# A change to a kernel

A Trainium2 kernel in Tile. Each change is traced through the code before it is run; then its result is given, and at the end why.

## The inputs

From the reference program:

~~~python
D_MODEL = 2048
BATCH = 1
SEQ = 256
DEPTH = 1
NSA_HEADS = 16
NSA_KV_GROUPS = 4
NSA_HEAD_DIM = 128
CMP_BLOCK = 32
CMP_STRIDE = 16
SLC_BLOCK = 64
SLC_TOP_N = 16
WINDOW = 512
WIN_Q_BLOCK = 128
SLC_Q_CHUNK = 32
RET_HEADS = 8
RET_KEY_DIM = 128
RET_VAL_DIM = 256
RET_CHUNK = 128
D_FF = 5632
N_ADA = 9
EPS = 1e-6
SEL_FORCE = 1e4
NSA_WIDTH = NSA_HEADS * NSA_HEAD_DIM
KV_WIDTH = NSA_KV_GROUPS * NSA_HEAD_DIM
RET_QK_WIDTH = RET_HEADS * RET_KEY_DIM
RET_V_WIDTH = RET_HEADS * RET_VAL_DIM
IN_SPLITS = (NSA_WIDTH, 6 * KV_WIDTH, 3 * NSA_HEADS, RET_QK_WIDTH, RET_QK_WIDTH, RET_V_WIDTH, RET_V_WIDTH, D_MODEL, D_MODEL)
N_IN = sum(IN_SPLITS)
kernel_name = 'hybrid_nsa_retention_macaron'
_drawn_inputs = setup_inputs
def setup_inputs(seed: int = 0) -> dict:
    key = jax.random.key(seed)
    ks = jax.random.split(key, 20)
    f32 = jnp.float32
    dh = NSA_HEAD_DIM
    def nrm(k, shape, fan_in):
        return jax.random.normal(k, shape, f32) * (fan_in ** -0.5)
    return {
        'x': jax.random.normal(ks[0], (BATCH, SEQ, D_MODEL), f32),
        'c': jax.random.normal(ks[1], (BATCH, D_MODEL), f32),
        'w_ada': 0.5 * nrm(ks[2], (DEPTH, D_MODEL, N_ADA * D_MODEL), D_MODEL),
        'b_ada': 0.01 * jax.random.normal(ks[3], (DEPTH, N_ADA * D_MODEL), f32),
        'g_norm': 1.0 + 0.02 * jax.random.normal(ks[4], (DEPTH, 3, D_MODEL), f32),
        'w_ffn_gate': nrm(ks[5], (DEPTH, 2, D_MODEL, D_FF), D_MODEL),
        'w_ffn_up': nrm(ks[6], (DEPTH, 2, D_MODEL, D_FF), D_MODEL),
        'w_ffn_down': nrm(ks[7], (DEPTH, 2, D_FF, D_MODEL), D_FF),
        'w_in': nrm(ks[8], (DEPTH, D_MODEL, N_IN), D_MODEL),
        'g_qk': 1.0 + 0.02 * jax.random.normal(ks[9], (DEPTH, 4, dh), f32),
        'cmp_pos': 0.02 * jax.random.normal(ks[10], (DEPTH, 2, CMP_BLOCK, dh), f32),
        'cmp_w1': nrm(ks[11], (DEPTH, 2, CMP_BLOCK * dh, dh), CMP_BLOCK * dh),
        'cmp_b1': 0.01 * jax.random.normal(ks[12], (DEPTH, 2, dh), f32),
        'cmp_w2': nrm(ks[13], (DEPTH, 2, dh, dh), dh),
        'ret_gn_gain': 1.0 + 0.02 * jax.random.normal(ks[14], (DEPTH, RET_HEADS, RET_VAL_DIM), f32),
        'w_proj_nsa': nrm(ks[15], (DEPTH, NSA_WIDTH, D_MODEL), NSA_WIDTH),
        'w_proj_ret': nrm(ks[16], (DEPTH, RET_V_WIDTH, D_MODEL), RET_V_WIDTH),
        'w_out': nrm(ks[17], (DEPTH, D_MODEL, D_MODEL), D_MODEL),
    }
def setup_inputs(seed=0):
    import zlib
    import numpy as np
    out = dict(_drawn_inputs(seed))
    spreads = {}
    factors = {'b_ada': 6.18,
     'g_norm': 8.0,
     'g_qk': 8.0,
     'cmp_pos': 8.0,
     'cmp_b1': 8.0,
     'ret_gn_gain': 8.0}
    for name, (base, spread) in spreads.items():
        noise = np.random.default_rng([zlib.crc32(name.encode()), seed]).standard_normal(out[name].shape)
        drawn = base * np.exp(spread * noise) if base else spread * noise
        out[name] = __import__('jax').numpy.asarray(drawn.astype(out[name].dtype))
    for name, factor in factors.items():
        out[name] = (out[name] * factor).astype(out[name].dtype)
    return out
~~~

## The kernel

This version passes the check below. Parts that the changes do not touch are left out, as marked.

~~~python
import math
from collections import deque
from contextlib import ExitStack
import numpy as np
import concourse.bass as bass
import concourse.tile as tile
from concourse import mybir
from concourse._compat import with_exitstack
F32 = mybir.dt.float32
F32R = mybir.dt.float32r
AF = mybir.ActivationFunctionType
ALU = mybir.AluOpType
AX = mybir.AxisListType
PSUM = bass.MemoryType.PSUM
P = 128
D = 2048
KT = D // P
S = 256
DFF = 5632
NCH = 512
EPS = 1e-6
TINY = float(np.finfo(np.float32).tiny)
HEADS, GROUPS, DH = 16, 4, 128
NCMP = (S - 32) // 16 + 1
RH, DK, DV = 8, 128, 256
O_KV, O_GL = 2048, 5120
O_QR, O_KR, O_VR, O_GR, O_GA, O_GB = 5168, 6192, 7216, 9264, 11312, 13360
RAW, PREP = 6, 3
SLOPES = [2.0 ** (-8.0 * (i + 1) / HEADS) for i in range(HEADS)]
C_ID, C_D, C_BC, C_MC, C_END = 0, 128, 384, 384 + 2 * HEADS * NCMP, 384 + 2 * HEADS * NCMP + 2 * NCMP
def constants():
    k = np.zeros((P, C_END), np.float64)
    k[:, C_ID:C_ID + P] = np.eye(P)
    q, j = np.arange(P)[:, None], np.arange(S)[None, :]
    dist = P + q - j
    k[:, C_D:C_D + S] = np.where(dist >= 0, dist, 1e32)
    t = np.arange(S).reshape(2, P).T[:, :, None]
    start = 16 * np.arange(NCMP)[None, None, :]
    valid = start + 31 <= t
    sl = np.array(SLOPES)[None, None, :, None]
    bias = -sl * (t - (start + 15.5))[:, :, None, :]
    k[:, C_BC:C_MC] = np.where(valid[:, :, None, :], bias, -1e30).reshape(P, -1)
    k[:, C_MC:C_END] = valid.reshape(P, -1)
    lg = np.log1p(-np.exp2(-5.0 - np.arange(RH)))
    diff = np.arange(S)[None, :] - np.arange(P)[:, None]
    dec = np.where(diff[:, None, :] >= 0, np.exp(lg[None, :, None] * np.maximum(diff, 0)[:, None, :]), 0.0)
    return k.astype(np.float32), (dec * DK ** -0.5).astype(np.float32)
@with_exitstack
def block_kernel(ctx: ExitStack, tc: tile.TileContext, I, konst, decay, out):
    nc = tc.nc
    x_d = I["x"][0]
    ctx.enter_context(tc.manual_schedule())
    cp = ctx.enter_context(tc.tile_pool(name="cp", bufs=1))
    wp = ctx.enter_context(tc.tile_pool(name="wp", bufs=PREP))
    ap_ = ctx.enter_context(tc.tile_pool(name="ap", bufs=9))
    tp = ctx.enter_context(tc.tile_pool(name="tp", bufs=2))
    sp = ctx.enter_context(tc.tile_pool(name="sp", bufs=3))
    pp = ctx.enter_context(tc.tile_pool(name="pp", bufs=4, space=PSUM))
    def act_hi(dt=F32R):
        return ap_.tile([P, 4, S], dt, tag="ahi", name="ahi")
    def act_lo(dt=F32R):
        return ap_.tile([P, 4, S], dt, tag="alo", name="alo")
    def t4(shape=(P, 2, NCH)):
        return tp.tile(list(shape), F32, tag="t4", name="t4", bufs=8)
    def t2(shape=(P, NCH)):
        return tp.tile(list(shape), F32, tag="t2", name="t2", bufs=6)
    def small(n, tag):
        return sp.tile([P, n], F32, tag=tag, name=tag)
    def mx(shape=(P, NCH)):
        return pp.tile(list(shape), F32, tag="mx", name="mx")
    def accb():
        return pp.tile([P, NCH], F32, tag="acc", name="accb")
    items, micro = [], deque()
    def weights(src, nk, n, fn):
        items.append(("w", src, nk, n, fn))
    def push(*fns):
        micro.extend(fns)
    def drain():
        while micro:
            f = micro.popleft()
            if f:
                f()
    def split(raw_ap, hi_ap, lo_ap):
        nc.scalar.activation(hi_ap, raw_ap, AF.Copy)
        nc.vector.tensor_tensor(lo_ap, raw_ap, hi_ap.bitcast(F32), op=ALU.subtract)
    def run():
        stream = [it for it in items if it[0] in "wa"]
        raws, split_, st = {}, {}, {"dma": 0, "prep": 0, "w": 0}
        def dma():
            i = st["dma"]
            _, src, nk, n, _ = stream[i]
            raw = wp.tile([P, 2 * NCH], F32, tag="raw", name="raw", bufs=RAW)
# ... lines 93 to 102 left out
        def prep():
            i = st["prep"]
            kind, _, nk, n, fn = stream[i]
            raw = raws.pop(i)
            if kind == "w":
                hi = wp.tile([P, 2 * NCH], F32R, tag="whi", name="whi")
                lo = wp.tile([P, 2 * NCH], F32R, tag="wlo", name="wlo")
                split(raw[:, :nk * n], hi[:, :nk * n], lo[:, :nk * n])
                split_[i] = (hi[:, :nk * n].rearrange("p (a n) -> p a n", a=nk),
                             lo[:, :nk * n].rearrange("p (a n) -> p a n", a=nk))
                st["w"] += 1
            else:
                fn(raw[:, :nk * n].rearrange("p (a n) -> p a n", a=nk))
            st["prep"] += 1
            if st["dma"] < len(stream):
                dma()
        for _ in range(RAW):
            dma()
        at, nw = 0, 0
        for it in items:
            if it[0] == "do":
                it[1]()
                continue
            while st["prep"] < len(stream) and (st["prep"] <= at or st["w"] < nw + PREP):
                if stream[st["prep"]][0] == "w" and st["w"] >= nw + PREP:
                    break
                prep()
            if it[0] == "w":
                it[4](*split_.pop(at))
                nw += 1
                if micro:
                    f = micro.popleft()
                    if f:
                        f()
            at += 1
        drain()
    def rows(src, kt, nk, c0, n):
        return src[kt * P:(kt + nk) * P, c0:c0 + n].rearrange("(a p) n -> p a n", p=P)
    def unit(ps, act, kts, nk, n, K, hi, lo):
        for a in range(nk):
            kt = kts + a
            for t in range(2):
                xh, xl = act(kt, t)
                o = ps[t][:, :n]
                nc.tensor.matmul(o, xh, hi[:, a, :], start=kt == 0, stop=False)
                nc.tensor.matmul(o, xh, lo[:, a, :], start=False, stop=False)
                nc.tensor.matmul(o, xl, hi[:, a, :], start=False, stop=kt == K - 1)
    def chunk(act, src, K, n, done, nk=2, banks=accb):
        ps = []
        def step(kt):
            def f(hi, lo):
                if kt == 0:
                    for _ in range(2):
                        ps.append(banks())
                unit(ps, act, kt, nk, n, K, hi, lo)
                if kt + nk == K:
                    done(ps)
            return f
        return [("w", src(kt, nk), nk, n, step(kt)) for kt in range(0, K, nk)]
    def acts(his, los):
        def f(kt, t):
            return his[kt // 4][:, kt % 4, t * P:(t + 1) * P], los[kt // 4][:, kt % 4, t * P:(t + 1) * P]
        return f
    kc = cp.tile([P, C_END], F32, name="kc")
    nc.sync.dma_start(kc, konst)
    ident = kc[:, C_ID:C_ID + P]
    dist = kc[:, C_D:C_D + S]
    bias_c = kc[:, C_BC:C_MC].rearrange("p (t h c) -> p t h c", t=2, h=HEADS)
    mask_c = kc[:, C_MC:C_END].rearrange("p (t c) -> p t c", t=2)
    r1 = t2([P, P])
    r2 = t2([P, P])
    nc.sync.dma_start(r1[0:16], I["c"].rearrange("b (k p) -> (b k) p", p=P))
    x = cp.tile([P, 2, D], F32, name="x")
    for t in range(2):
        nc.sync.dma_start(x[:, t], x_d[t * P:(t + 1) * P, :])
    nc.sync.dma_start(r1[16:64], I["g_norm"][0].rearrange("i (k p) -> (i k) p", p=P))
    nc.sync.dma_start(r1[64:128], I["cmp_pos"][0].rearrange("i j p -> (i j) p"))
    b_rows = I["b_ada"].rearrange("b (i k p) -> (b i k) p", k=KT, p=P)
    nc.vector.memset(r2, 0.0)
    for i in range(3):
        nc.sync.dma_start(r2[32 * i:32 * i + 32], b_rows[48 * i:48 * i + 32])
    nc.sync.dma_start(r2[96:100], I["g_qk"][0])
    nc.sync.dma_start(r2[100:102], I["cmp_b1"][0])
    nc.sync.dma_start(r2[102:118], I["ret_gn_gain"][0].rearrange("h (a p) -> (h a) p", p=P))
    w2 = cp.tile([P, 2, DH], F32, name="w2")
    nc.sync.dma_start(w2, I["cmp_w2"][0].rearrange("i e f -> e i f"))
    ones = cp.tile([P, P], F32, name="ones")
    nc.vector.memset(ones, 1.0)
    mhalf = cp.tile([P, 8], F32, name="mhalf")
    nc.vector.memset(mhalf, -0.5)
    cols = cp.tile([P, 2 * P], F32, name="cols")
    for i, r in enumerate((r1, r2)):
        ps = mx([P, P])
        nc.tensor.transpose(ps, r, ident)
        nc.vector.tensor_copy(cols[:, i * P:(i + 1) * P], ps)
    cond = cp.tile([P, KT], F32, name="cond")
    nc.scalar.activation(cond, cols[:, 0:16], AF.Silu)
    g_norm = cols[:, 16:64].rearrange("p (i k) -> p i k", i=3)
    pos = cols[:, 64:128].rearrange("p (i j) -> p i j", i=2)
    b_col = cols[:, 128:224].rearrange("p (i k) -> p i k", i=6)
    g_qk = cols[:, 224:228]
    b1 = cols[:, 228:230]
    gain = cols[:, 230:246]
    gq = cp.tile([P, 1], F32, name="gq")
    nc.vector.tensor_scalar(gq, g_qk[:, 0:1], DH ** -0.5, None, op0=ALU.mult)
    mod = cp.tile([P, 2, KT], F32, name="mod")
    gates = cp.tile([P, 2, 48], F32, name="gates")
    ss = cp.tile([P, 2, 4], F32, name="ss")
    gt = cp.tile([P, D], F32, name="gt")
    def rsqrt_mean(o, ssq, n):
        w = o.shape[-1]
        nc.gpsimd.tensor_scalar(o, ssq, 1.0 / n, EPS, op0=ALU.mult, op1=ALU.add)
        nc.gpsimd.tensor_tensor(o, o, mhalf[:, :w], op=ALU.pow)
    def ada(i, n, done):
        box = []
        def step(kt):
            def f(raw):
                if kt == 0:
                    box.append(cp.tile([P, NCH], F32, tag="aacc", name="aacc", bufs=2))
                for a in range(2):
                    k = cond[:, kt + a:kt + a + 1]
                    if kt + a == 0:
                        nc.vector.tensor_scalar(box[0], raw[:, a], k, None, op0=ALU.mult)
                    else:
                        nc.vector.scalar_tensor_tensor(box[0], raw[:, a], k, box[0], op0=ALU.mult, op1=ALU.add)
            return f
        its = [("a", rows(I["w_ada"][0], kt, 2, i * D + n * NCH, NCH), 2, NCH, step(kt)) for kt in range(0, KT, 2)]
        return its + [("do", lambda: done(box[0]))]
    def ada_cols(i, n):
        lay, scale = divmod(i, 3)
        def done(acc):
            ps = mx([P, NCH])
            for k in range(4):
                nc.tensor.matmul(ps[:, k:k + 1], acc[:, k * P:(k + 1) * P], ones[:, 0:1], start=True, stop=True)
            o = mod[:, scale, 4 * n:4 * n + 4]
            nc.vector.tensor_tensor(o, ps[:, 0:4], b_col[:, 2 * lay + scale, 4 * n:4 * n + 4], op=ALU.add)
            if scale:
                nc.vector.scalar_tensor_tensor(o, o, 1.0, g_norm[:, lay, 4 * n:4 * n + 4], op0=ALU.add, op1=ALU.mult)
        return ada(i, n, done)
    def ada_gate(i, n, factor):
        br = []
        def load():
            br.append(t2([P, NCH]))
            c0 = i * D + n * NCH
            nc.sync.dma_start(br[0][0:1, :], I["b_ada"][0:1, c0:c0 + NCH])
        def done(acc):
            ps = mx()
            nc.tensor.matmul(ps, ones, acc, start=True, stop=False)
            nc.tensor.matmul(ps, ones[0:1, :], br[0][0:1, :], start=False, stop=True)
            nc.scalar.activation(gt[:, n * NCH:(n + 1) * NCH], ps, AF.Copy, scale=factor)
        return [("do", load)] + ada(i, n, done)
    def interleave(main, fill, units):
        o, k, w = [], 0, 0
        nf = sum(f[0] == "a" for f in fill)
        given = 0
        for it in main:
            o.append(it)
            if it[0] == "w":
                w += 1
                while k < len(fill) and (given < nf * w / units or fill[k][0] == "do"):
                    given += fill[k][0] == "a"
                    o.append(fill[k])
                    k += 1
        return o + fill[k:]
    def square(t, n):
        j = t2()
        nc.scalar.activation(j, x[:, t, n * NCH:(n + 1) * NCH], AF.Square, accum_out=ss[:, t, n:n + 1])
    def rstd_x():
        r = small(2, "rx")
        nc.vector.tensor_reduce(r, ss, axis=AX.X, op=ALU.add)
        rsqrt_mean(r, r, D)
        return r
    def modulate(src, n, lay, his, los):
        h32 = t4([P, 4, S])
        for k in range(4):
            kt = 4 * n + k
            nc.vector.tensor_scalar(h32[:, k], src(k), mod[:, 1, kt:kt + 1], mod[:, 0, kt:kt + 1],
                                    op0=ALU.mult, op1=ALU.add)
        hi = act_hi()
        lo = act_lo()
        split(h32, hi, lo)
        his.append(hi)
        los.append(lo)
    def x_transposed(r, n):
        xs = t4()
        for t in range(2):
            nc.vector.tensor_scalar(xs[:, t], x[:, t, n * NCH:(n + 1) * NCH], r[:, t:t + 1], None, op0=ALU.mult)
        return to_banks(lambda t, k: xs[:, t, k * P:(k + 1) * P])
    def to_banks(src):
        banks = []
        for b in range(2):
            ps = mx([P, 2, S])
            for a in range(2):
                for t in range(2):
                    nc.tensor.transpose(ps[:, a, t * P:(t + 1) * P], src(t, 2 * b + a), ident)
            banks.append(ps)
        return banks
    def norm(lay, his, los):
        r = rstd_x()
        for n in range(4):
            banks = x_transposed(r, n)
            modulate(lambda k: banks[k // 2][:, k % 2], n, lay, his, los)
    def split_banks(banks, hi, lo, scale=None):
        for b, ps in enumerate(banks):
            h = hi[:, 2 * b:2 * b + 2]
            nc.scalar.activation(h, ps, AF.Copy)
            nc.vector.tensor_tensor(lo[:, 2 * b:2 * b + 2], ps, h.bitcast(F32), op=ALU.subtract)
    def add_x(ps, n, last):
        for t in range(2):
            y = t2()
            nc.vector.tensor_tensor(y, ps[t], gt[:, n * NCH:(n + 1) * NCH], op=ALU.mult)
            xs = x[:, t, n * NCH:(n + 1) * NCH]
            nc.gpsimd.tensor_tensor(xs, xs, y, op=ALU.add)
            if last:
                last(t, n)
    def ffn(l, his, los, last, first=None):
        act = acts(his, los)
        wg, wu, wd = (I[k][0, l] for k in ("w_ffn_gate", "w_ffn_up", "w_ffn_down"))
        sg, shi, slo = {}, {}, {}
        def src(w, c):
            return lambda kt, nk: rows(w, kt, nk, c * NCH, NCH)
        def gate_done(c):
            def f(ps):
                sg[c] = t4()
                for t in range(2):
                    nc.scalar.activation(sg[c][:, t], ps[t], AF.Silu)
            return f
        def up_done(c):
            def f(ps):
                g = sg.pop(c)
                for t in range(2):
                    nc.vector.tensor_tensor(g[:, t], ps[t], g[:, t], op=ALU.mult)
                def tr():
                    shi[c] = act_hi()
                    slo[c] = act_lo()
                    banks = to_banks(lambda t, k: g[:, t, k * P:(k + 1) * P])
                    split_banks(banks, shi[c], slo[c])
                push(None, tr)
            return f
        def pair(c):
            g = [] if first and c < 1 else chunk(act, src(wg, c), KT, NCH, gate_done(c))
            u = chunk(act, src(wu, c), KT, NCH, up_done(c))
            return g, u
        its = []
        groups = ((0, 1, 2, 3), (4, 5, 6, 7), (8, 9, 10))
        if first:
            g0 = chunk(act, src(wg, 0), KT, NCH, gate_done(0))
            u0 = chunk(act, src(wu, 0), KT, NCH, up_done(0))
            g1 = chunk(act, src(wg, 1), KT, NCH, gate_done(1), banks=mx)
            for j in range(4):
                its += first(j)
                for q in (g0, u0, g1):
                    its += q[2 * j:2 * j + 2]
        for gi, group in enumerate(groups):
            for c in group:
                if not (first and c < 2):
                    its += chunk(act, src(wg, c), KT, NCH, gate_done(c))
                if not (first and c < 1):
                    its += chunk(act, src(wu, c), KT, NCH, up_done(c))
            for n in range(4):
                def dact(kt, t, group=group):
                    c = group[kt // 4]
                    return (shi[c][:, kt % 4, t * P:(t + 1) * P], slo[c][:, kt % 4, t * P:(t + 1) * P])
                def ddone(ps, n=n, fin=last if gi == 2 else None):
                    add_x(ps, n, fin)
                k0 = group[0] * 4
                its += chunk(dact, lambda kt, nk, k0=k0, n=n: rows(wd, k0 + kt, nk, n * NCH, NCH),
                             4 * len(group), NCH, ddone)
        return its
    for t in range(2):
        for n in range(4):
            square(t, n)
    xT = cp.tile([P, KT, S], F32, tag="big", name="xT")
    r = rstd_x()
    for n in range(4):
        banks = x_transposed(r, n)
        for b in range(2):
            nc.scalar.activation(xT[:, 4 * n + 2 * b:4 * n + 2 * b + 2], banks[b], AF.Copy)
    h1, l1 = [], []
    def first(j):
        def mk():
            modulate(lambda k: xT[:, 4 * j + k], j, 0, h1, l1)
        return ada_cols(1, j) + ada_cols(0, j) + [("do", mk)]
    f1 = ffn(0, h1, l1, square, first)
    head, w = [], 0
    while w < 24:
        head.append(f1.pop(0))
        w += head[-1][0] == "w"
    items.extend(head)
    fill = [it for n in range(4) for it in ada_gate(2, n, 0.5)]
    body = f1[:48 + 8]
    items.extend(interleave(f1[:40], fill, 40))
    fill = [it for i in (3, 4) for n in range(4) for it in ada_cols(i, n)]
    items.extend(interleave(f1[40:], fill, len(f1) - 44))
    u_hi, u_lo = [], []
    w1 = [[], []]
    for i in range(2):
        def ld(i=i):
            for b in range(4):
                w = act_hi(F32) if i == 0 else act_lo(F32)
                w = w.rearrange("p a s -> p (a s)").rearrange("p (j e) -> p j e", e=DH)
                nc.sync.dma_start(w, I["cmp_w1"][0, i, b * 8 * P:(b + 1) * 8 * P, :].rearrange("(j p) e -> p j e", p=P))
                w1[i].append(w)
        at = len(items) - 10 - 8 * i
        items.insert(at, ("do", ld))
    items.append(("do", lambda: (drain(), norm(1, u_hi, u_lo))))
    u = acts(u_hi, u_lo)
    win = I["w_in"][0]
    mix = []
    def in_chunk(c0, n, done, nk=2):
        return chunk(u, lambda kt, k: rows(win, kt, k, c0, n), KT, n, done, nk)
    def seg_chunk(c0, width, s, g, n, done):
        def src(kt, nk):
            v = win[kt * P:(kt + nk) * P, c0:c0 + width * s].rearrange("(a p) (s w) -> p a s w", p=P, s=s)
            return v[:, :, :, g * n:(g + 1) * n]
        return chunk(u, src, KT, s * n, done)
    def evac(ps, func=AF.Copy):
        o = t4()
        for t in range(2):
            nc.scalar.activation(o[:, t], ps[t], func)
        return o
    kcT = cp.tile([P, GROUPS * NCMP], F32, name="kcT")
    vc = cp.tile([P, GROUPS, DH], F32, name="vc")
    def compress(i):
        def done(ps):
            z = evac(ps)
            box = {}
            def tr():
                zT = t4([P, 4, S])
                banks = to_banks(lambda t, k: z[:, t, k * P:(k + 1) * P])
                for b in range(2):
                    nc.vector.tensor_copy(zT[:, 2 * b:2 * b + 2], banks[b])
                zp = []
                for h in range(2):
                    zz = t4([P, GROUPS, NCMP, 16])
                    src = bass.AP(tensor=zT.tensor, offset=zT.offset + 16 * h,
                                  ap=[list(zT.ap[0]), [S, GROUPS], [16, NCMP], [1, 16]])
                    pb = pos[:, i, 16 * h:16 * h + 16][:, None, None, :].to_broadcast([P, GROUPS, NCMP, 16])
                    nc.vector.tensor_tensor(zz, src, pb, op=ALU.add)
                    zp.append(zz)
                box["zp"] = zp
            def first_layer(b):
                def f():
                    if b == 0:
                        box["ps"] = mx()
                    for jj in range(8):
                        j = 8 * b + jj
                        nc.tensor.matmul(box["ps"][:, :60], w1[i][b][:, jj, :],
                                         box["zp"][j // 16][:, :, :, j % 16], start=j == 0, stop=j == 31)
                    if b == 3:
                        g = small(60, "g60")
                        nc.scalar.activation(g, box["ps"][:, :60], AF.Gelu_apprx_tanh, bias=b1[:, i:i + 1])
                        box["g"] = g
                return f
            def second_layer():
                g = box["g"]
                ps2 = mx()
                if i == 1:
                    for k in range(GROUPS):
                        nc.tensor.matmul(ps2[0:NCMP, k * DH:(k + 1) * DH], g[:, k * NCMP:(k + 1) * NCMP],
                                         w2[:, 1, :], start=True, stop=True)
                    nc.vector.tensor_copy(vc[0:NCMP], ps2[0:NCMP, :].rearrange("p (g d) -> p g d", g=GROUPS))
                    return
                nc.tensor.matmul(ps2[0:60, :DH], g, w2[:, 0, :], start=True, stop=True)
                kn = t2([P, DH])
                junk = t2([P, DH])
                sc = small(1, "s1")
                nc.vector.tensor_copy(kn[0:60], ps2[0:60, :DH])
                nc.vector.scalar_tensor_tensor(junk[0:60], kn[0:60], 1.0, kn[0:60], op0=ALU.mult, op1=ALU.mult,
                                               accum_out=sc[0:60])
                nc.gpsimd.tensor_scalar(sc[0:60], sc[0:60], 1.0 / DH, EPS, op0=ALU.mult, op1=ALU.add)
                nc.gpsimd.tensor_tensor(sc[0:60], sc[0:60], mhalf[0:60, 0:1], op=ALU.pow)
                nc.vector.tensor_scalar(kn[0:60], kn[0:60], sc[0:60], None, op0=ALU.mult)
                box["kn"] = kn
            def to_kcT():
                ps3 = mx()
                nc.tensor.transpose(ps3[:, :60], box["kn"][0:60, :], ident[0:60, 0:60])
                nc.vector.tensor_scalar(kcT, ps3[:, :60], g_qk[:, 1:2], None, op0=ALU.mult)
            push(tr, None, *[first_layer(b) for b in range(4)], None, second_layer)
            if i == 0:
                push(None, to_kcT)
        return done
    def gl_done(ps):
        for t in range(2):
            nc.scalar.activation(gates[:, t], ps[t][:, :48], AF.Sigmoid)
    mix += in_chunk(O_KV, NCH, compress(0))
    mix += in_chunk(O_KV + NCH, NCH, compress(1))
    mix += in_chunk(O_GL, 48, gl_done, nk=16)
    o_hi, o_lo = [], []
    def normed(src, n):
        sc = small(8, "s8")
        junk = t2([P, DH])
        for i, s in enumerate(src):
            nc.vector.scalar_tensor_tensor(junk, s, 1.0, s, op0=ALU.mult, op1=ALU.mult, accum_out=sc[:, i:i + 1])
        rsqrt_mean(sc[:, :n], sc[:, :n], DH)
        return sc
    def attention(g):
        box = {}
        B3 = [P, 4, DH]
        def kv_done(ps):
            kv = evac(ps)
            box["kv"] = kv
            for t in range(2):
                ks = [kv[:, t, s * DH:(s + 1) * DH] for s in (0, 2)]
                sc = normed(ks, 2)
                for i, k in enumerate(ks):
                    nc.gpsimd.tensor_scalar(k, k, sc[:, i:i + 1], None, op0=ALU.mult)
        def q_done(ps):
            q = evac(ps)
# ... lines 512 to 526 left out
        def q_tr():
            qT = t4([P, 4, S])
            banks = to_banks(lambda t, k: box["q"][:, t, k * DH:(k + 1) * DH])
            for b in range(2):
                nc.vector.tensor_scalar(qT[:, 2 * b:2 * b + 2], banks[b], gq, None, op0=ALU.mult)
            box["qT"] = qT
        def weigh(p, sums, gate, n):
            nc.gpsimd.tensor_scalar(sums, sums, TINY, None, op0=ALU.max)
            nc.vector.reciprocal(sums, sums)
            nc.gpsimd.tensor_tensor(sums, sums, gate, op=ALU.mult)
# ... lines 537 to 562 left out
        def c_tr():
# ... lines 564 to 570 left out
            box["pcT"] = pT
        def scores(br, t):
            def f():
                n = P * (t + 1)
# ... lines 575 to 596 left out
            return f
        def p_tr(br, t):
            def f():
                s = box["p", br, t]
                for j in range(t + 1):
                    ps = mx([P, 4, P])
                    for h in range(4):
                        nc.tensor.transpose(ps[:, h], s[:, h, j * P:(j + 1) * P], ident)
                    pT = t2([P, 4, P])
                    if j:
                        nc.vector.tensor_copy(pT, ps)
                    else:
                        nc.scalar.activation(pT, ps, AF.Copy)
                    box["pT", br, t, j] = pT
            return f
        def pv(t, brs, cmp_):
            def f():
                start = ("o", t) not in box
                if start:
                    box["o", t] = mx()
                ps = box["o", t]
                for br in brs:
                    for j in range(t + 1):
                        nc.tensor.matmul(ps, box["kv"][:, j, (2 * br + 1) * DH:(2 * br + 2) * DH],
                                         box["pT", br, t, j].rearrange("p h q -> p (h q)"), start=start, stop=False)
                        start = False
                if cmp_:
                    nc.tensor.matmul(ps, vc[0:NCMP, g, :], box["pcT"][0:NCMP, t], start=False, stop=True)
                    if t:
                        o_hi.append(act_hi())
                        o_lo.append(act_lo())
                    hi = o_hi[g][:, :, t * P:(t + 1) * P]
                    lo = o_lo[g][:, :, t * P:(t + 1) * P]
                    pq = ps.rearrange("p (h q) -> p h q", h=4)
                    nc.scalar.activation(hi, pq, AF.Copy)
                    nc.vector.tensor_tensor(lo, pq, hi.bitcast(F32), op=ALU.subtract)
# ... lines 633 to 641 left out
    def retention(qd):
        box = {}
        def qk_done(ps):
# ... lines 645 to 647 left out
            box["dec"] = dec
            def tr():
                qkT = t4([P, 4, S])
                banks = to_banks(lambda t, k: qk[:, t, k * P:(k + 1) * P])
                for b in range(2):
                    nc.vector.tensor_copy(qkT[:, 2 * b:2 * b + 2], banks[b])
                box["qkT"] = qkT
            push(None, tr, None, scores(0), scores(1))
        def v_done(ps):
            box["v"] = evac(ps)
        def g_done(ps):
            box["g"] = evac(ps, AF.Silu)
            push(None, y(0), y(1), None, y_tr(0), y_tr(1))
        def scores(h):
            def f():
                qkT, dec = box["qkT"], box["dec"]
                ps = mx()
                nc.tensor.matmul(ps[:, :S], qkT[:, 2 + h, :P], qkT[:, h, :], start=True, stop=True)
                nc.tensor.matmul(ps[:, S:S + P], qkT[:, 2 + h, P:], qkT[:, h, P:], start=True, stop=True)
                sT = t2([P, S + P])
                nc.vector.tensor_tensor(sT[:, :S], ps[:, :S], dec[:, h, :], op=ALU.mult)
                nc.vector.tensor_tensor(sT[:, S:], ps[:, S:S + P], dec[:, h, :P], op=ALU.mult)
                box["s", h] = sT
            return f
        def y(h):
            def f():
                sT, v, G = box["s", h], box["v"], box["g"]
                vh = slice(h * DV, (h + 1) * DV)
                ps = mx([P, 2, DV])
                nc.tensor.matmul(ps[:, 0], sT[:, :P], v[:, 0, vh], start=True, stop=True)
                nc.tensor.matmul(ps[:, 1], sT[:, P:S], v[:, 0, vh], start=True, stop=False)
                nc.tensor.matmul(ps[:, 1], sT[:, S:], v[:, 1, vh], start=False, stop=True)
                st = sp.tile([P, 2, 6], F32, name="bst")
                mv = sp.tile([P, 2, 2], F32, name="bmv")
                rs = small(2, "rs")
                for t in range(2):
                    nc.vector.bn_stats(st[:, t], ps[:, t])
                    nc.vector.bn_aggr(mv[:, t], st[:, t])
                nc.gpsimd.tensor_scalar(rs, mv[:, :, 1], EPS, None, op0=ALU.add)
                nc.gpsimd.tensor_tensor(rs, rs, mhalf[:, :2], op=ALU.pow)
                yn = t2([P, 2, DV])
                for t in range(2):
                    nc.vector.tensor_scalar(yn[:, t], ps[:, t], mv[:, t, 0:1], rs[:, t:t + 1],
                                            op0=ALU.subtract, op1=ALU.mult)
                nc.gpsimd.tensor_tensor(yn, yn, G[:, :, vh], op=ALU.mult)
                box["y", h] = yn
            return f
        def y_tr(h):
            def f():
                yn = box["y", h]
                if h == 0:
                    r_hi.append(act_hi())
                    r_lo.append(act_lo())
                ps = mx([P, 2, S])
                for a in range(2):
                    for t in range(2):
                        nc.tensor.transpose(ps[:, a, t * P:(t + 1) * P], yn[:, t, a * P:(a + 1) * P], ident)
                for a in range(2):
                    kt = 4 * qd + 2 * h + a
                    gc = gain[:, kt:kt + 1]
                    hi, lo = r_hi[qd][:, 2 * h + a], r_lo[qd][:, 2 * h + a]
                    nc.scalar.activation(hi, ps[:, a], AF.Copy, scale=gc)
                    nc.vector.scalar_tensor_tensor(lo, ps[:, a], gc, hi.bitcast(F32), op0=ALU.mult, op1=ALU.subtract)
# ... lines 711 to 715 left out
    A = []
    def proj(w, act, n, done):
        return chunk(act, lambda kt, nk: rows(w, kt, nk, n * NCH, NCH), KT, NCH, done)
    def a_done(n):
        def f(ps):
            if not A:
                A.append(cp.tile([P, 2, D], F32, tag="big", name="A"))
            for t in range(2):
                nc.scalar.activation(A[0][:, t, n * NCH:(n + 1) * NCH], ps[t], AF.Copy)
        return f
    def ga_done(n):
        def f(ps):
            g = evac(ps, AF.Sigmoid)
            a = A[0][:, :, n * NCH:(n + 1) * NCH]
            nc.gpsimd.tensor_tensor(a, a, g, op=ALU.mult)
        return f
    m_hi, m_lo, sgb = [], [], {}
    def gb_done(n):
        def f(ps):
            sgb[n] = evac(ps, AF.Sigmoid)
        return f
    def merge(n):
        def f():
            m_hi.append(act_hi())
            m_lo.append(act_lo())
            banks = to_banks(lambda t, k: A[0][:, t, n * NCH + k * P:n * NCH + (k + 1) * P])
            split_banks(banks, m_hi[n], m_lo[n])
        return f
    def b_done(n):
        def f(ps):
            g = sgb.pop(n)
            a = A[0][:, :, n * NCH:(n + 1) * NCH]
            for t in range(2):
                nc.vector.tensor_tensor(g[:, t], ps[t], g[:, t], op=ALU.mult)
            nc.gpsimd.tensor_tensor(a, a, g, op=ALU.add)
            if n == 0:
                push(None, None, merge(0))
        return f
    for n in range(4):
        mix += proj(I["w_proj_nsa"][0], acts(o_hi, o_lo), n, a_done(n))
    mix += retention(1) + retention(2) + retention(3)
    for n in range(4):
        mix += in_chunk(O_GA + n * NCH, NCH, ga_done(n))
    for n in range(4):
        mix += in_chunk(O_GB + n * NCH, NCH, gb_done(n))
        if n == 3:
            mix.append(("do", lambda: push(merge(1), None, merge(2))))
        mix += proj(I["w_proj_ret"][0], acts(r_hi, r_lo), n, b_done(n))
    mix.append(("do", lambda: push(merge(3))))
    for n in range(4):
        mix += proj(I["w_out"][0], acts(m_hi, m_lo), n, lambda ps, n=n: add_x(ps, n, square))
    fill = [it for n in range(4) for it in ada_gate(5, n, 1.0)]
    fill += [it for i in (6, 7) for n in range(4) for it in ada_cols(i, n)]
    items.extend(interleave(mix, fill, 250))
    h3, l3 = [], []
    items.append(("do", lambda: (drain(), norm(2, h3, l3))))
    def store(t, n):
        nc.sync.dma_start(out[0, t * P:(t + 1) * P, n * NCH:(n + 1) * NCH], x[:, t, n * NCH:(n + 1) * NCH])
    f3 = ffn(1, h3, l3, store)
    fill = [it for n in range(4) for it in ada_gate(8, n, 0.5)]
    items.extend(interleave(f3, fill, 50))
    run()
_INS = ["x", "c", "w_ada", "b_ada", "g_norm", "w_ffn_gate", "w_ffn_up", "w_ffn_down", "w_in", "g_qk", "cmp_pos",
        "cmp_w1", "cmp_b1", "cmp_w2", "ret_gn_gain", "w_proj_nsa", "w_proj_ret", "w_out"]
def kernel(**inputs):
    import concourse.bacc as bacc
    from concourse.bass_utils import run_bass_kernel_spmd
    nc = bacc.Bacc("TRN2", target_bir_lowering=False, num_devices=1, dynamic_dma_scratch_size=1024)
    arrays, aps = {}, {}
    for name in _INS:
        a = np.ascontiguousarray(inputs[name])
        arrays[f"in_{name}_dram"] = a
        aps[name] = nc.dram_tensor(f"in_{name}_dram", a.shape, mybir.dt.from_np(a.dtype), kind="ExternalInput").ap()
    consts = []
    for name, a in zip(("const_dram", "decay_dram"), constants()):
        arrays[name] = a
        consts.append(nc.dram_tensor(name, a.shape, F32, kind="ExternalInput").ap())
    out = nc.dram_tensor("out_0_dram", (1, S, D), F32, kind="ExternalOutput").ap()
# ... lines 794 to 798 left out
~~~

## The check

Each version is built for the chip and then run in the instruction-level simulator with its race detector on. The run must end, and the outputs must be finite and agree with the reference within bounds. A version can fail by a data race, a semaphore race, a deadlock, NaN or inf, wrong values, a read of memory that it has not written, or a refusal by the build. The simulator fills memory that was never written with NaN and refuses most reads of bytes that still belong to an earlier tile. Tile gives a tile its slot at its first write; tiles of one tag take their slots in the order in which the code first writes them, while other ready work may be reordered; a deadlock over slots is found when the kernel is built.

## Change 1, to the kernel above

~~~diff
--- before.py
+++ after.py
@@ -62,8 +62,8 @@
         return ap_.tile([P, 4, S], dt, tag="alo", name="alo")
     def t4(shape=(P, 2, NCH)):
         return tp.tile(list(shape), F32, tag="t4", name="t4", bufs=8)
-    def t2(shape=(P, NCH)):
-        return tp.tile(list(shape), F32, tag="t2", name="t2", bufs=6)
+    def t2(shape=(P, NCH), dt=F32):
+        return tp.tile(list(shape), dt, tag="t2", name="t2", bufs=6)
     def small(n, tag):
         return sp.tile([P, n], F32, tag=tag, name=tag)
     def mx(shape=(P, NCH)):
@@ -164,39 +164,48 @@
             return his[kt // 4][:, kt % 4, t * P:(t + 1) * P], los[kt // 4][:, kt % 4, t * P:(t + 1) * P]
         return f
     kc = cp.tile([P, C_END], F32, name="kc")
-    nc.sync.dma_start(kc, konst)
+    nc.sync.dma_start(kc[:, C_ID:C_D], konst[:, C_ID:C_D])
     ident = kc[:, C_ID:C_ID + P]
     dist = kc[:, C_D:C_D + S]
     bias_c = kc[:, C_BC:C_MC].rearrange("p (t h c) -> p t h c", t=2, h=HEADS)
     mask_c = kc[:, C_MC:C_END].rearrange("p (t c) -> p t c", t=2)
-    r1 = t2([P, P])
-    r2 = t2([P, P])
-    nc.sync.dma_start(r1[0:16], I["c"].rearrange("b (k p) -> (b k) p", p=P))
-    x = cp.tile([P, 2, D], F32, name="x")
-    for t in range(2):
-        nc.sync.dma_start(x[:, t], x_d[t * P:(t + 1) * P, :])
-    nc.sync.dma_start(r1[16:64], I["g_norm"][0].rearrange("i (k p) -> (i k) p", p=P))
-    nc.sync.dma_start(r1[64:128], I["cmp_pos"][0].rearrange("i j p -> (i j) p"))
-    b_rows = I["b_ada"].rearrange("b (i k p) -> (b i k) p", k=KT, p=P)
-    nc.vector.memset(r2, 0.0)
-    for i in range(3):
-        nc.sync.dma_start(r2[32 * i:32 * i + 32], b_rows[48 * i:48 * i + 32])
-    nc.sync.dma_start(r2[96:100], I["g_qk"][0])
-    nc.sync.dma_start(r2[100:102], I["cmp_b1"][0])
-    nc.sync.dma_start(r2[102:118], I["ret_gn_gain"][0].rearrange("h (a p) -> (h a) p", p=P))
-    w2 = cp.tile([P, 2, DH], F32, name="w2")
-    nc.sync.dma_start(w2, I["cmp_w2"][0].rearrange("i e f -> e i f"))
     ones = cp.tile([P, P], F32, name="ones")
     nc.vector.memset(ones, 1.0)
+    ones_r = cp.tile([P, P], F32R, name="ones_r")
+    nc.scalar.activation(ones_r, ones, AF.Copy)
     mhalf = cp.tile([P, 8], F32, name="mhalf")
     nc.vector.memset(mhalf, -0.5)
     cols = cp.tile([P, 2 * P], F32, name="cols")
-    for i, r in enumerate((r1, r2)):
-        ps = mx([P, P])
-        nc.tensor.transpose(ps, r, ident)
-        nc.vector.tensor_copy(cols[:, i * P:(i + 1) * P], ps)
     cond = cp.tile([P, KT], F32, name="cond")
-    nc.scalar.activation(cond, cols[:, 0:16], AF.Silu)
+    x = cp.tile([P, 2, D], F32, name="x")
+    w2 = cp.tile([P, 2, DH], F32, name="w2")
+    r0 = t2([P, P])
+    nc.sync.dma_start(r0[0:16], I["c"].rearrange("b (k p) -> (b k) p", p=P))
+    ps0 = mx([P, P])
+    nc.tensor.transpose(ps0[:, 0:16], r0[0:16], ident[0:16, 0:16])
+    nc.scalar.activation(cond, ps0[:, 0:16], AF.Silu)
+    def load_small():
+        for t in range(2):
+            nc.sync.dma_start(x[:, t], x_d[t * P:(t + 1) * P, :])
+        r1 = t2([P, P])
+        r2 = t2([P, P])
+        nc.vector.memset(r1[0:32], 0.0)
+        nc.sync.dma_start(r1[16:64], I["g_norm"][0].rearrange("i (k p) -> (i k) p", p=P))
+        nc.sync.dma_start(r1[64:128], I["cmp_pos"][0].rearrange("i j p -> (i j) p"))
+        b_rows = I["b_ada"].rearrange("b (i k p) -> (b i k) p", k=KT, p=P)
+        nc.vector.memset(r2[96:128], 0.0)
+        for i in range(3):
+            nc.sync.dma_start(r2[32 * i:32 * i + 32], b_rows[48 * i:48 * i + 32])
+        nc.sync.dma_start(r2[96:100], I["g_qk"][0])
+        nc.sync.dma_start(r2[100:102], I["cmp_b1"][0])
+        nc.sync.dma_start(r2[102:118], I["ret_gn_gain"][0].rearrange("h (a p) -> (h a) p", p=P))
+        nc.sync.dma_start(kc[:, C_D:], konst[:, C_D:])
+        nc.sync.dma_start(w2, I["cmp_w2"][0].rearrange("i e f -> e i f"))
+        for i, r in enumerate((r1, r2)):
+            ps = mx([P, P])
+            nc.tensor.transpose(ps, r, ident)
+            nc.vector.tensor_copy(cols[:, i * P:(i + 1) * P], ps)
+        nc.vector.tensor_scalar(gq, g_qk[:, 0:1], DH ** -0.5, None, op0=ALU.mult)
     g_norm = cols[:, 16:64].rearrange("p (i k) -> p i k", i=3)
     pos = cols[:, 64:128].rearrange("p (i j) -> p i j", i=2)
     b_col = cols[:, 128:224].rearrange("p (i k) -> p i k", i=6)
@@ -204,7 +213,6 @@
     b1 = cols[:, 228:230]
     gain = cols[:, 230:246]
     gq = cp.tile([P, 1], F32, name="gq")
-    nc.vector.tensor_scalar(gq, g_qk[:, 0:1], DH ** -0.5, None, op0=ALU.mult)
     mod = cp.tile([P, 2, KT], F32, name="mod")
     gates = cp.tile([P, 2, 48], F32, name="gates")
     ss = cp.tile([P, 2, 4], F32, name="ss")
@@ -231,14 +239,25 @@
     def ada_cols(i, n):
         lay, scale = divmod(i, 3)
         def done(acc):
-            ps = mx([P, NCH])
+            ps = over_partitions(acc)
+            o4 = small(4, "o4")
+            junk = t2([P, P])
             for k in range(4):
-                nc.tensor.matmul(ps[:, k:k + 1], acc[:, k * P:(k + 1) * P], ones[:, 0:1], start=True, stop=True)
+                nc.vector.scalar_tensor_tensor(junk, ps[:, k * P:(k + 1) * P], 1.0, ident, op0=ALU.mult, op1=ALU.mult,
+                                               accum_out=o4[:, k:k + 1])
             o = mod[:, scale, 4 * n:4 * n + 4]
-            nc.vector.tensor_tensor(o, ps[:, 0:4], b_col[:, 2 * lay + scale, 4 * n:4 * n + 4], op=ALU.add)
+            nc.vector.tensor_tensor(o, o4, b_col[:, 2 * lay + scale, 4 * n:4 * n + 4], op=ALU.add)
             if scale:
                 nc.vector.scalar_tensor_tensor(o, o, 1.0, g_norm[:, lay, 4 * n:4 * n + 4], op0=ALU.add, op1=ALU.mult)
         return ada(i, n, done)
+    def over_partitions(acc):
+        hi = t2(dt=F32R)
+        lo = t2(dt=F32R)
+        split(acc, hi, lo)
+        ps = mx()
+        nc.tensor.matmul(ps, ones_r, hi, start=True, stop=False)
+        nc.tensor.matmul(ps, ones_r, lo, start=False, stop=True)
+        return ps
     def ada_gate(i, n, factor):
         br = []
         def load():
@@ -246,9 +265,8 @@
             c0 = i * D + n * NCH
             nc.sync.dma_start(br[0][0:1, :], I["b_ada"][0:1, c0:c0 + NCH])
         def done(acc):
-            ps = mx()
-            nc.tensor.matmul(ps, ones, acc, start=True, stop=False)
-            nc.tensor.matmul(ps, ones[0:1, :], br[0][0:1, :], start=False, stop=True)
+            nc.vector.tensor_tensor(acc[0:1], acc[0:1], br[0][0:1], op=ALU.add)
+            ps = over_partitions(acc)
             nc.scalar.activation(gt[:, n * NCH:(n + 1) * NCH], ps, AF.Copy, scale=factor)
         return [("do", load)] + ada(i, n, done)
     def interleave(main, fill, units):
@@ -272,22 +290,6 @@
         nc.vector.tensor_reduce(r, ss, axis=AX.X, op=ALU.add)
         rsqrt_mean(r, r, D)
         return r
-    def modulate(src, n, lay, his, los):
-        h32 = t4([P, 4, S])
-        for k in range(4):
-            kt = 4 * n + k
-            nc.vector.tensor_scalar(h32[:, k], src(k), mod[:, 1, kt:kt + 1], mod[:, 0, kt:kt + 1],
-                                    op0=ALU.mult, op1=ALU.add)
-        hi = act_hi()
-        lo = act_lo()
-        split(h32, hi, lo)
-        his.append(hi)
-        los.append(lo)
-    def x_transposed(r, n):
-        xs = t4()
-        for t in range(2):
-            nc.vector.tensor_scalar(xs[:, t], x[:, t, n * NCH:(n + 1) * NCH], r[:, t:t + 1], None, op0=ALU.mult)
-        return to_banks(lambda t, k: xs[:, t, k * P:(k + 1) * P])
     def to_banks(src):
         banks = []
         for b in range(2):
@@ -297,11 +299,34 @@
                     nc.tensor.transpose(ps[:, a, t * P:(t + 1) * P], src(t, 2 * b + a), ident)
             banks.append(ps)
         return banks
-    def norm(lay, his, los):
+    def x_scaled(n):
+        o = t4([P, 4, S])
+        banks = to_banks(lambda t, k: x[:, t, n * NCH + k * P:n * NCH + (k + 1) * P])
+        for k in range(4):
+            nc.vector.tensor_scalar(o[:, k], banks[k // 2][:, k % 2], mod[:, 1, 4 * n + k:4 * n + k + 1], None, op0=ALU.mult)
+        return o
+    def rstd_rows():
         r = rstd_x()
+        dg = t2([P, 2, P])
+        for t in range(2):
+            nc.vector.tensor_scalar(dg[:, t], ident, r[:, t:t + 1], None, op0=ALU.mult)
+        ps = mx([P, 2, S])
+        nc.tensor.matmul(ps[:, 0], ones, dg.rearrange("p t s -> p (t s)"), start=True, stop=True)
+        return ps[:, 0]
+    def norm(xa, his, los):
+        xa.append(x_scaled(3))
+        r = rstd_rows()
         for n in range(4):
-            banks = x_transposed(r, n)
-            modulate(lambda k: banks[k // 2][:, k % 2], n, lay, his, los)
+            h = xa[n]
+            for b in range(2):
+                hb = h[:, 2 * b:2 * b + 2]
+                nc.vector.tensor_tensor(hb, hb, r[:, None, :].to_broadcast([P, 2, S]), op=ALU.mult)
+            his.append(act_hi())
+            los.append(act_lo())
+            for k in range(4):
+                b = mod[:, 0, 4 * n + k:4 * n + k + 1]
+                nc.scalar.activation(his[n][:, k], h[:, k], AF.Identity, bias=b)
+                nc.vector.scalar_tensor_tensor(los[n][:, k], h[:, k], b, his[n][:, k].bitcast(F32), op0=ALU.add, op1=ALU.subtract)
     def split_banks(banks, hi, lo, scale=None):
         for b, ps in enumerate(banks):
             h = hi[:, 2 * b:2 * b + 2]
@@ -312,7 +337,7 @@
             y = t2()
             nc.vector.tensor_tensor(y, ps[t], gt[:, n * NCH:(n + 1) * NCH], op=ALU.mult)
             xs = x[:, t, n * NCH:(n + 1) * NCH]
-            nc.gpsimd.tensor_tensor(xs, xs, y, op=ALU.add)
+            (nc.vector if last and n == 3 else nc.gpsimd).tensor_tensor(xs, xs, y, op=ALU.add)
             if last:
                 last(t, n)
     def ffn(l, his, los, last, first=None):
@@ -339,20 +364,16 @@
                     split_banks(banks, shi[c], slo[c])
                 push(None, tr)
             return f
-        def pair(c):
-            g = [] if first and c < 1 else chunk(act, src(wg, c), KT, NCH, gate_done(c))
-            u = chunk(act, src(wu, c), KT, NCH, up_done(c))
-            return g, u
         its = []
         groups = ((0, 1, 2, 3), (4, 5, 6, 7), (8, 9, 10))
         if first:
             g0 = chunk(act, src(wg, 0), KT, NCH, gate_done(0))
             u0 = chunk(act, src(wu, 0), KT, NCH, up_done(0))
             g1 = chunk(act, src(wg, 1), KT, NCH, gate_done(1), banks=mx)
+            its += first(0)
             for j in range(4):
-                its += first(j)
-                for q in (g0, u0, g1):
-                    its += q[2 * j:2 * j + 2]
+                w = [it for q in (g0, u0, g1) for it in q[2 * j:2 * j + 2]]
+                its += interleave(w, first(j + 1), 6) if j < 3 else w
         for gi, group in enumerate(groups):
             for c in group:
                 if not (first and c < 2):
@@ -369,28 +390,49 @@
                 its += chunk(dact, lambda kt, nk, k0=k0, n=n: rows(wd, k0 + kt, nk, n * NCH, NCH),
                              4 * len(group), NCH, ddone)
         return its
-    for t in range(2):
+    xT = cp.tile([P, KT, S], F32, tag="big", name="xT")
+    def x_normed():
+        load_small()
+        for t in range(2):
+            for n in range(4):
+                square(t, n)
+        r = rstd_x()
         for n in range(4):
-            square(t, n)
-    xT = cp.tile([P, KT, S], F32, tag="big", name="xT")
-    r = rstd_x()
-    for n in range(4):
-        banks = x_transposed(r, n)
-        for b in range(2):
-            nc.scalar.activation(xT[:, 4 * n + 2 * b:4 * n + 2 * b + 2], banks[b], AF.Copy)
+            xs = t4()
+            for t in range(2):
+                nc.vector.tensor_scalar(xs[:, t], x[:, t, n * NCH:(n + 1) * NCH], r[:, t:t + 1], None, op0=ALU.mult)
+            banks = to_banks(lambda t, k: xs[:, t, k * P:(k + 1) * P])
+            for b in range(2):
+                nc.scalar.activation(xT[:, 4 * n + 2 * b:4 * n + 2 * b + 2], banks[b], AF.Copy)
     h1, l1 = [], []
     def first(j):
         def mk():
-            modulate(lambda k: xT[:, 4 * j + k], j, 0, h1, l1)
-        return ada_cols(1, j) + ada_cols(0, j) + [("do", mk)]
-    f1 = ffn(0, h1, l1, square, first)
+            h32 = t4([P, 4, S])
+            for k in range(4):
+                kt = 4 * j + k
+                nc.vector.tensor_scalar(h32[:, k], xT[:, kt], mod[:, 1, kt:kt + 1], mod[:, 0, kt:kt + 1],
+                                        op0=ALU.mult, op1=ALU.add)
+            h1.append(act_hi())
+            l1.append(act_lo())
+            split(h32, h1[j], l1[j])
+        o = ada_cols(1, j) + ada_cols(0, j) + [("do", mk)]
+        if j == 0:
+            o.insert(3, ("do", x_normed))
+        return o
+    def squared(xa):
+        def f(t, n):
+            square(t, n)
+            if t == 1 and n < 3:
+                push(None, lambda: xa.append(x_scaled(n)))
+        return f
+    xa2, xa3 = [], []
+    f1 = ffn(0, h1, l1, squared(xa2), first)
     head, w = [], 0
     while w < 24:
         head.append(f1.pop(0))
         w += head[-1][0] == "w"
     items.extend(head)
     fill = [it for n in range(4) for it in ada_gate(2, n, 0.5)]
-    body = f1[:48 + 8]
     items.extend(interleave(f1[:40], fill, 40))
     fill = [it for i in (3, 4) for n in range(4) for it in ada_cols(i, n)]
     items.extend(interleave(f1[40:], fill, len(f1) - 44))
@@ -405,7 +447,7 @@
                 w1[i].append(w)
         at = len(items) - 10 - 8 * i
         items.insert(at, ("do", ld))
-    items.append(("do", lambda: (drain(), norm(1, u_hi, u_lo))))
+    items.append(("do", lambda: (drain(), norm(xa2, u_hi, u_lo))))
     u = acts(u_hi, u_lo)
     win = I["w_in"][0]
     mix = []
@@ -482,12 +524,25 @@
             if i == 0:
                 push(None, to_kcT)
         return done
-    def gl_done(ps):
-        for t in range(2):
-            nc.scalar.activation(gates[:, t], ps[t][:, :48], AF.Sigmoid)
+    def gate_logits(hi, lo):
+        ps = mx([P, 2, S])
+        o = ps[0:48, 0]
+        for kt in range(KT):
+            xh, xl = u_hi[kt // 4][:, kt % 4], u_lo[kt // 4][:, kt % 4]
+            nc.tensor.matmul(o, hi[:, kt], xh, start=kt == 0, stop=False)
+            nc.tensor.matmul(o, hi[:, kt], xl, start=False, stop=False)
+            nc.tensor.matmul(o, lo[:, kt], xh, start=False, stop=kt == KT - 1)
+        gT = t2([P, S])
+        nc.scalar.activation(gT[0:48], o, AF.Sigmoid)
+        def tr():
+            ps = mx()
+            for t in range(2):
+                nc.tensor.transpose(ps[:, 48 * t:48 * t + 48], gT[0:48, t * P:(t + 1) * P], ident[0:48, 0:48])
+            nc.vector.tensor_copy(gates, ps[:, :96].rearrange("p (t c) -> p t c", t=2))
+        push(tr)
     mix += in_chunk(O_KV, NCH, compress(0))
     mix += in_chunk(O_KV + NCH, NCH, compress(1))
-    mix += in_chunk(O_GL, 48, gl_done, nk=16)
+    mix.append(("w", rows(win, 0, KT, O_GL, 48), KT, 48, gate_logits))
     o_hi, o_lo = [], []
     def normed(src, n):
         sc = small(8, "s8")
@@ -763,12 +818,12 @@
         mix += proj(I["w_proj_ret"][0], acts(r_hi, r_lo), n, b_done(n))
     mix.append(("do", lambda: push(merge(3))))
     for n in range(4):
-        mix += proj(I["w_out"][0], acts(m_hi, m_lo), n, lambda ps, n=n: add_x(ps, n, square))
+        mix += proj(I["w_out"][0], acts(m_hi, m_lo), n, lambda ps, n=n: add_x(ps, n, squared(xa3)))
     fill = [it for n in range(4) for it in ada_gate(5, n, 1.0)]
     fill += [it for i in (6, 7) for n in range(4) for it in ada_cols(i, n)]
     items.extend(interleave(mix, fill, 250))
     h3, l3 = [], []
-    items.append(("do", lambda: (drain(), norm(2, h3, l3))))
+    items.append(("do", lambda: (drain(), norm(xa3, h3, l3))))
     def store(t, n):
         nc.sync.dma_start(out[0, t * P:(t + 1) * P, n * NCH:(n + 1) * NCH], x[:, t, n * NCH:(n + 1) * NCH])
     f3 = ffn(1, h3, l3, store)
~~~

### Trace

1. Inventory, in diff order.
   - `t2` gains a dtype. The tag and its 6 slots stay.
   - Setup: only `kc[:, C_ID:C_D]` loads first. `ones_r` (F32R, 512 B) is new. `cond` comes from a 16-row transpose of `r0`.
   - `load_small` holds the x loads, `r1`, `r2`, the rest of `kc`, `w2`, `cols` and `gq`.
   - `ada_cols`: `over_partitions` (two `t2`, one `mx`), `junk` (`t2`), new tag `o4`.
   - `ada_gate`: the bias is added to row 0 of `acc`.
   - `norm` works on stored `x_scaled` tiles (`t4`) and a PSUM row of rstd.
   - `add_x` for n == 3 adds on vector where `last` is given. `pair` and `body` go.
   - `ffn` head: `first(0)`, then `interleave(w, first(j + 1), 6)`.
   - `x_normed` is inserted at index 3 of `first(0)`.
   - `squared` pushes `x_scaled(n)` for n < 3.
   - Gate logits are computed transposed, with a deferred `tr`.

2. Are all rows of `r1` and `r2` written before their transposes? In `r1`, rows 0-31 are memset, then 16-63 and 64-127 are loaded. In `r2`, 0-95 come from three loads, 96-127 from the memset, and 96-117 are loaded over it. The starts 0 and 96 are quadrant starts. Overlapping writes are on the same tile, so Tile orders them. Every row is covered.

3. Does anything read `cond`, `cols`, `gq` or `kc[:, C_D:]` early? `cond` needs `r0[0:16]` and `ident[0:16, 0:16]`, both loaded first; its output is [128,16]. The ada steps read only `cond`. The first `done` is at index 9 after the insertion, behind `x_normed` at index 3. `gq` is a closure name, bound before `run()`. The names resolve in time.

4. Arithmetic of `ada_cols`: `ones_r` times hi plus lo puts the column sums on every partition. Multiplying by `ident` and accumulating picks element k*128+p into `o4[p, k]`, as wanted. In `scalar_tensor_tensor` only `ps` is PSUM, so the one-PSUM-input rule holds. The gate bias is added to one row and summed once. Both matmul operands are F32R tiles written by engines.

5. `norm`: `dg` is [P,2,P], and the ones matmul gives `ps[:, 0]` = r for token t*128+q, 256 columns. `h * r + shift` equals the old formula, since `x_scaled` multiplies by `mod[:, 1]`. Is that scale ready? f1 without the head has 88+88+88-24 = 240 w items; the slice [40:] has 200, units 196, with 64 a items. `x_scaled(0)` runs at w = 183, when 59 or more are given, and 40 are needed. n=1 runs at 189 (48 needed) and n=2 at 195 (at least 63 given, 56 needed). n=3 runs in `norm`. The tiles in `xa` number four of 8 `t4` slots. This place is sound.

6. Gate logits: hi is [P,16,48], the output `ps[0:48, 0]` is 48 by 256, one accumulation group with `start` only at kt 0. The two transposes write 48 columns each, and `gates` is filled from 96. The deferred `tr` sits in the FIFO `micro` ahead of anything attention(0) pushes later. The gate readers are partly left out; nothing printed shows an early one.

7. PSUM: `g1` holds two `mx` banks through the head; `over_partitions` takes one more. `tr` of chunk 0 takes two, making four. `x_normed` runs before `g1` opens. Four slots suffice.

8. SBUF growth is 512 B for `ones_r` and three small slots for `o4`, about 0.6 KiB. Printed tiles come to roughly 223,500 B, but left-out lines allocate too, so the exact total cannot be formed. No refusal can be derived.

9. The changed stream order and the look-ahead in `run`. Prep goes on while `st["prep"] <= at or st["w"] < nw + PREP`, with PREP = 3. An "a" item calls its step inside prep, and a step with kt 0 does `box.append(cp.tile(... tag="aacc" ... bufs=2))` and writes it. How many accumulators are opened before the first `done`?
   - Before the change the stream was a×16, w×6, a×16. At item 0 prep takes 16 a (two accumulators) and 3 w, then stops. Both `done` calls run before the next a's are prepared, once nw reaches 4. Two slots suffice.
   - After the change, `interleave(w, first(1), 6)` has nf = 16. After its first w, given < 2.67, so three a's follow. The stream is a×16, w, a, a, a, w, a, a, a, w.
   - At item 0 (at = 0, nw = 0), prep takes a×16, opening acc1 (`ada_cols(1,0)`) and acc2 (`ada_cols(0,0)`). `st["w"]` is still 0. It takes w (1), then stream index 17, which is `ada_cols(1,1)` at kt 0 and opens acc3. It continues to w = 3 at stream index 24 and stops.
   - No "do" item has run by then: `x_normed` is at items index 3 and `done(acc1)` at index 9.

10. Could acc3 have a free slot? Slots are acc1 and acc2. acc1 is released after its last reader, the `split(acc, hi, lo)` in its `done`: a scalar Copy and a vector subtract. In code order both come after acc3's `tensor_scalar(box[0], raw[:, a], k, ...)` on vector. With vector in program order, that write waits for a subtract queued behind it on the same engine.

11. Does another route release it? The kernel enters `tc.manual_schedule()`, which suggests written order is kept. If later ready work could be hoisted, `x_normed` and `done(acc1)` do not depend on acc3, and the cycle would open. The sync queue tightens it in written order. `raw` has 6 slots, and the loads issued within that prep run stand before the x loads of `load_small`; those reusing the raws read by acc3's steps cannot start. `done(acc1)` reads `b_col` from `cols`, behind the same queue. Nothing printed shows reordering under the manual schedule.

12. The later fills are milder. `ada_gate` at 32 a's over 40 w's looks about 3 a's past a `done`, so at most the finished and the next accumulator are open. Only the head, at 2.67 a's per w directly behind two already open accumulators, overruns two slots.

13. Weighing: values, initialised bytes and operand rules appear sound. The one fault found is the third `aacc` tile opened while acc1 and acc2 both await readers later in the code. In kept order it is certain and would be met at build as a slot deadlock. The remaining doubt is whether the scheduler may hoist the readers. The forecast is a deadlock.

Verdict before the run: it deadlocks (chance of passing: 27 in 100).

### Result

The version deadlocked.

~~~text
DeadlockException: Deadlock detected!
Tile aacc_184 (needed by I-185, InstTensorScalarPtr from kernel.py::233) is waiting for a slot of tag 'aacc' (without tag= or offset=, a tile's tag is its name) of pool 'cp' (bufs=2); all of that tag's slots are held by aacc_112, aacc_145.
Tile raw_187 (needed by I-188, InstDMACopy from kernel.py::101) is waiting for a slot of tag 'raw' (without tag= or offset=, a tile's tag is its name) of pool 'wp' (bufs=6); all of that tag's slots are held by raw_160, raw_164, raw_168, raw_172, raw_176, raw_182.
If the tiles on a line above must be live at the same time, raise bufs= for their tag or give some of them another tag.
  line 849, in kernel: with tile.TileContext(nc) as tc:
~~~

## Trying a fix

Steps 9 and 10 found this: aacc_184 is acc3, while aacc_112 and aacc_145, holding both slots, are acc1 and acc2; raw_187 queues behind it. Starting `first(1)` after the third w keeps acc3 beyond the initial PREP = 3 look-ahead, needing no extra SBUF.

~~~diff
--- before.py
+++ after.py
@@ -374,5 +374,6 @@
             for j in range(4):
                 w = [it for q in (g0, u0, g1) for it in q[2 * j:2 * j + 2]]
-                its += interleave(w, first(j + 1), 6) if j < 3 else w
+                lead = 0 if j else PREP - 1
+                its += w[:lead] + interleave(w[lead:], first(j + 1) if j < 3 else [], 6 - lead)
         for gi, group in enumerate(groups):
             for c in group:
~~~

Item 0 now prepares sixteen a's and three w's and stops; acc3 opens once nw is 1, after both `done` calls. In later segments at most the finishing and the next accumulator are open, so two slots suffice. The chief risk is a hidden second fault: `over_partitions` adds two live `t2` tiles to six slots shared with attention, whose push order is left out. SBUF is unchanged by the patch, but its exact total stays unknown. Chance of passing: 77 in 100.

The patched version passed the check.

The run confirms that moving `first(1)` behind two lead w's ends the slot deadlock; the risk the forecast saw in `t2` did not show, though the patched version was not run on a chip. It cures the fault without extra slots, but gives up interleaving `first(1)` across the first two w's. `run` still does not count open accumulators, so a denser fill elsewhere would need the same care.

## Why change 1 failed

The rule is a slot rule. The check says that a tile takes its slot at its first write, and a slot is released only after every access to the tile that holds it, here the reads in its `done`. In the kernel before change 1, six `w` items separated the second accumulator from the third, so the look-ahead reached the third only after both `done` calls were written.

On a chip. The build stops while the instructions are being ordered, so no program exists and nothing reaches a chip.

The trace in hindsight. The forecast was right. Step 9 decided it, and step 10 tied the slot to a reader written later; both hold. The result settles the doubt of step 11: no reader was hoisted to free a slot. Its remark on the `raw` loads is borne out by the message's second line. Step 6 on gate readers and step 8 on the space total rested on left-out lines. The patched version passed with those places unchanged, so neither brought a second fault in that run.

To carry over. When a change interleaves items whose preparation already allocates and writes tiles, run the look-ahead loop from the first item. Where the written order is kept, count at each opening the tiles of that tag whose last access is not yet written, the new tile included, against that tag's `bufs`.
